# A change to a kernel

A Trainium2 kernel in Tile. Each change is traced through the code before it is run; then its result is given, and at the end why.

## The inputs

From the reference program:

~~~python
D_MODEL = 2048
BATCH = 1
SEQ = 256
DEPTH = 2
N_MIXERS = 3
ROPE_THETA = 500000.0
ROPE_FRACTION = 4
Q_BLOCK = 128
NORM_EPS = 1e-6
ADA_CHUNKS = 6
FFN_HIDDEN = -(-8 * D_MODEL // (3 * 256)) * 256
DA_HEADS = D_MODEL // 128
DA_QK_DIM = 64
DA_V_DIM = 2 * DA_QK_DIM
DA_Q_COLS = DA_HEADS * 2 * DA_QK_DIM
DA_IN = 2 * DA_Q_COLS + DA_HEADS * DA_V_DIM
SSD_INNER = 2 * D_MODEL
SSD_HEAD_DIM = 64
SSD_HEADS = SSD_INNER // SSD_HEAD_DIM
SSD_GROUPS = 8
SSD_HPG = SSD_HEADS // SSD_GROUPS
SSD_STATE = 128
SSD_CONV = 4
SSD_CHUNK = 128
SSD_CONV_DIM = SSD_INNER + 2 * SSD_GROUPS * SSD_STATE
SSD_IN = SSD_INNER + SSD_CONV_DIM + SSD_HEADS
SA_HEADS = D_MODEL // 128
SA_KV_HEADS = 4
SA_HEAD_DIM = 128
SA_REP = SA_HEADS // SA_KV_HEADS
IDX_HEADS = 16
IDX_DIM = 64
TOPK_MAX = 256
SA_IN = SA_HEADS * SA_HEAD_DIM + 2 * SA_KV_HEADS * SA_HEAD_DIM + IDX_HEADS * IDX_DIM + IDX_DIM + IDX_HEADS
kernel_name = 'hybrid_diffattn_ssd_dsa_block'
~~~

The reference program's inputs, by name, type and shape:

~~~text
x: float32 [1, 256, 2048]
c: float32 [1, 2048]
positions: int32 [1, 256]
norm1_g: float32 [2, 2048]
norm2_g: float32 [2, 2048]
ada_w: float32 [2, 2048, 12288]
ada_b: float32 [2, 12288]
ffn_w_gate_up: float32 [2, 2048, 11264]
ffn_w_down: float32 [2, 5632, 2048]
da_w_in: float32 [1, 2048, 6144]
da_w_out: float32 [1, 2048, 2048]
da_q_norm_g: float32 [1, 64]
da_k_norm_g: float32 [1, 64]
da_lambda_q1: float32 [1, 64]
da_lambda_k1: float32 [1, 64]
da_lambda_q2: float32 [1, 64]
da_lambda_k2: float32 [1, 64]
da_subln_g: float32 [1, 128]
ssd_w_in: float32 [1, 2048, 10304]
ssd_conv_w: float32 [1, 4, 6144]
ssd_conv_b: float32 [1, 6144]
ssd_dt_bias: float32 [1, 64]
ssd_a_log: float32 [1, 64]
ssd_d_skip: float32 [1, 64]
ssd_norm_g: float32 [1, 4096]
ssd_w_out: float32 [1, 4096, 2048]
sa_w_in: float32 [0, 2048, 4176]
sa_w_out: float32 [0, 2048, 2048]
sa_q_norm_g: float32 [0, 128]
sa_k_norm_g: float32 [0, 128]
sa_idx_k_norm_g: float32 [0, 64]
~~~

## The kernel

This version passes the check below. Parts that the changes do not touch are left out, as marked.

~~~python
import math
from collections import deque
from contextlib import ExitStack
import concourse.bass as bass
import concourse.tile as tile
from concourse import mybir
from concourse.bass_isa import ReduceOp
from concourse.masks import make_identity
from concourse._compat import with_exitstack
F32 = mybir.dt.float32
F32R = mybir.dt.float32r
BF16 = mybir.dt.bfloat16
I32 = mybir.dt.int32
AF = mybir.ActivationFunctionType
ALU = mybir.AluOpType
AX = mybir.AxisListType
PSUM = bass.MemoryType.PSUM
D = 2048
T = 256
F = 5632
EPS = 1e-6
NEG = -1.0e30
INV_FREQ = [1.0, 0.1939227432012558, 0.03760603070259094, 0.007292664609849453,
            0.0014142135623842478, 0.00027424818836152554, 5.3182957344688475e-05,
            1.0313385246263351e-05]
LAMBDA_INIT = 0.8 - 0.6 * math.exp(-0.3 * 0)
RAW_BUFS = 7
W_BUFS = 4
RIPE = 1
PACE = 4
EPI = 3
ADA_UNITS = 140
PIECES = {
# ... lines 34 to 40 left out
GRANULES = [(0, 256), (256, 256), (512, 512), (1024, 512), (1536, 512)]
LAG = 2
class Laid:
    def __init__(self, ap, name, rows, layer=0):
        self.ap, self.pieces = ap, PIECES[name]
        self.at, n = {}, 0
        for col, w in self.pieces:
            self.at[col] = n, w
            n += w
        self.width = n
        self.base = layer * rows * n
    def unit(self, row, col, n):
        at, w = self.at[col]
        assert w == n and row % 256 == 0
        return bass.AP(tensor=self.ap.tensor, offset=self.ap.offset + self.base + row * self.width + 256 * at,
                       ap=[[2 * n, 128], [1, 2 * n]])
def lay(w, name):
    import numpy as np
    parts = []
    for m in w:
        blocks = [m[:, c:c + n].reshape(-1, 2, 128, n).transpose(0, 2, 1, 3).reshape(m.shape[0] // 256, -1)
                  for c, n in PIECES[name]]
        parts.append(np.concatenate(blocks, axis=1).reshape(-1))
    return np.ascontiguousarray(np.concatenate(parts)[None, :])
def lay_mods(w):
    import numpy as np
    parts = []
    for v, kt, n in ((0, 4, 256), (1, 4, 256), (2, 8, 128)):
        for f in range(v * D, v * D + D, n):
            parts.append(w[:, f:f + n].reshape(16 // kt, kt, 128, n).transpose(0, 2, 1, 3).reshape(-1))
    return np.ascontiguousarray(np.concatenate(parts)[None, :])
def two_pi_parts():
    r = 2.0 * math.pi
    c1 = math.floor(r * 512.0) / 512.0
    r -= c1
    c2 = math.floor(r * 2.0 ** 21) / 2.0 ** 21
    r -= c2
    c3 = math.floor(r * 2.0 ** 33) / 2.0 ** 33
    return c1, c2, c3, r - c3
@with_exitstack
def block_kernel(ctx: ExitStack, tc: tile.TileContext, x, c, positions, norm1_g, norm2_g, ada_w, ada_b,
# ... lines 82 to 92 left out
        def __init__(self, engine, key, cost):
            self.engine, self.key, self.cost = engine, key, cost
        def __getattr__(self, name):
            fn = getattr(self.engine, name)
            def issue(dst, *a, **k):
                load[self.key] += self.cost(dst, a, k)
                return fn(dst, *a, **k)
            return issue
    def columns(ap):
        n = 1
        for d in ap.shape[1:]:
            n *= d
        return n
    pe = Metered(pe, "pe", lambda d, a, k: columns(d) * (0.42 if a and a[0].dtype == F32R else 0.84) + 3)
    dve = Metered(dve, "dve", lambda d, a, k: columns(d) * 1.04 + 65)
    const = ctx.enter_context(tc.tile_pool(name="const", bufs=1))
    rawp = ctx.enter_context(tc.tile_pool(name="rawp", bufs=RAW_BUFS))
    wp = ctx.enter_context(tc.tile_pool(name="wp", bufs=W_BUFS))
    actp = ctx.enter_context(tc.tile_pool(name="actp", bufs=4))
    rowp = ctx.enter_context(tc.tile_pool(name="rowp", bufs=1))
    t2 = ctx.enter_context(tc.tile_pool(name="t2", bufs=4))
    sm = ctx.enter_context(tc.tile_pool(name="sm", bufs=16))
    psum = ctx.enter_context(tc.tile_pool(name="psum", bufs=4, space=PSUM))
    ctx.enter_context(tc.manual_schedule())
    def bank(tag):
        return psum.tile([128, 512], F32, tag=tag, name=tag, bufs={"mm": 4, "wk": 3, "po": 1}[tag])
    def tmp(name="tmp"):
        return t2.tile([128, 512], F32, tag="t2", name=name)
    def small(n, name="sm"):
        return sm.tile([128, 8], F32, tag="sm", name=name)[:, :n]
    def small128(name):
        return t2.tile([128, 512], F32, tag="t2", name=name)[:, :128]
    def bcast(ap1, n):
        return bass.AP(tensor=ap1.tensor, offset=ap1.offset, ap=[[0, 128], [1, n]])
# ... lines 127 to 131 left out
    ripe = deque()
    ada = {"rate": 0.0, "acc": 0.0}
    free = {"wk": 3, "po": 1, "epi": EPI, "e0": 3, "e1": 1, "on": 1}
    def take(what, n=1):
        while free[what] < n:
            yield
        free[what] -= n
    def give(what, n=1):
        free[what] += n
    active = []
    pending = deque()
    def start(gen):
        if next(gen, StopIteration) is not StopIteration:
            active.append(gen)
        return gen
    gap = {"n": 0}
    hurry = []
    def step_all():
        for g in list(active):
            if next(g, StopIteration) is StopIteration:
                active.remove(g)
        gap["n"] -= 1
        if pending and gap["n"] <= 0 and pending[0][0]():
            _, g, n = pending.popleft()
            gap["n"] = n
            if next(g, StopIteration) is not StopIteration:
                active.append(g)
    def room():
        if not ada.get("metered"):
            return True
        if max(load["dve"] + 1200.0 * len(ripe), load["dma"]) > load["pe"] + ada["metered"]:
            return False
        return True
    stream = deque()
    def tick():
# ... lines 167 to 172 left out
        for r in ripe:
            r[0] -= 1
        ada["acc"] = min(ada["acc"] + ada["rate"], 4.0)
        for k in ("dve", "dma"):
            load[k] = max(load[k], load["pe"] - 4000.0)
        while ada["acc"] >= 1.0 and jobs and room():
            jobs.popleft()()
            ada["acc"] -= 1.0
        if not jobs:
            ada["acc"] = 0.0
        step_all()
    def flush_jobs(left=0):
        while len(jobs) > left:
            jobs.popleft()()
            while ripe:
                ripe.popleft()[1]()
        while ripe:
            ripe.popleft()[1]()
    def flush_steps():
        while active or pending:
            step_all()
    def step_until(gen):
        while gen in active:
            step_all()
    def pop():
        kind, fn = fifo.popleft()
        if kind == "c":
            fn()
            return
        if waiting["u"] <= 1:
            low_parts()
        done = fn()
        waiting[kind] -= 1 if done is None else done
        if kind == "u":
            tick()
    def flush():
        low_parts()
        while fifo:
            pop()
    def call(fn):
        fifo.append(("c", fn))
    def split_unit(w, row, col, n, p=wp):
        raw = rawp.tile([128, 2, 512], F32, tag="raw", name="raw")
        load["dma"] += 1270.0
        sp.dma_start(raw.rearrange("p a n -> p (a n)")[:, :2 * n], w.unit(row, col, n))
        raw = raw.rearrange("p a n -> p (a n)")[:, :2 * n].rearrange("p (a n) -> p a n", n=n)
        wh = p.tile([128, 2, 512], F32R, tag="wh", name="wh", bufs=W_BUFS)
        wl = p.tile([128, 2, 512], F32R, tag="wl", name="wl", bufs=W_BUFS)
        act.copy(wh[:, :, :n], raw)
        low_parts()
        lagging.append(lambda: dve.tensor_tensor(wl[:, :, :n], raw, wh[:, :, :n].bitcast(F32),
                                                 op=ALU.subtract))
        return wh, wl
    def low_parts():
        while lagging:
            lagging.pop(0)()
    def push_unit(w, row, col, n, mm):
        while waiting["u"] >= limit["u"]:
            pop()
        u = split_unit(w, row, col, n)
        waiting["u"] += 1
        fifo.append(("u", lambda: mm(u)))
    def load_raw(ap):
        raw = rawp.tile([128, 2, 512], F32, tag="raw", name="raw").rearrange("p a n -> p (a n)")
        sp.dma_start(raw, ap)
        return raw
    def push_raw(ap, fn):
        while len(stream) > 3:
            stream.popleft()[1]()
        raw = load_raw(ap)
        stream.append([LAG, lambda: fn(raw)])
    def products(ps, hl, half, w, n, first, last):
        h, l = hl
        wh, wl = w
        for a in range(2):
            k = 2 * half + a
            pe.matmul(ps[:, :n], h[:, k, :], wh[:, a, :n], start=first and a == 0, stop=False)
            pe.matmul(ps[:, :n], h[:, k, :], wl[:, a, :n], start=False, stop=False)
            pe.matmul(ps[:, :n], l[:, k, :], wh[:, a, :n], start=False, stop=last and a == 1)
    def feature_products(bk, hl, half, w, n, first, last):
        h, l = hl
        wh, wl = w
        for a in range(2):
            k = 2 * half + a
            for v, m in ((wh, h), (wh, l), (wl, h)):
                for f in range(n // 128):
                    o = (f % 2) * 256
                    pe.matmul(bk()[f // 2][:, o:o + 256], v[:, a, f * 128:(f + 1) * 128],
                              m[:, k, :], start=first and a == 0 and v is wh and m is h and f % 2 == 0,
                              stop=last and a == 1 and v is wl, skip_group_check=True)
    class Banks:
        def __init__(self, tags=("mm", "mm")):
            self.tags = tags
            self.b = None
        def __call__(self):
            if self.b is None:
                self.b = [bank(t) for t in self.tags]
            return self.b
    tail = []
    def push_features(bk, hq, w, row, col, n, first, last):
        def run(u, half):
            feature_products(bk, hq(), half, u, n, first and half == 0, last and half == 1)
        for half in range(2):
            push_unit(w, row + half * 256, col, n, lambda u, half=half: run(u, half))
    def push_k4(bk, hq, w, row, col, n, first, last, keep=False, between=None):
        def run(u, half):
            def block(b):
                products(bk()[b], hq()[b], half, u, n, first and half == 0, last and half == 1)
            if keep:
                tail.append(block)
                return 0
            for b in range(2):
                block(b)
                if hurry and b == 0:
                    step_all()
            return 1
# ... lines 289 to 294 left out
    def act_tiles():
        return (actp.tile([128, 4, 256], F32R, tag="ah", name="ah"),
                actp.tile([128, 4, 256], F32R, tag="al", name="al"))
    def blocks(hl):
        return [tuple(t[:, :, b * 128:(b + 1) * 128] for t in hl) for b in range(2)]
    def split_act(parts):
        h, l = act_tiles()
        for at, src in parts:
            act.copy(at(h), src)
            dve.tensor_tensor(at(l), src, at(h).bitcast(F32), op=ALU.subtract)
        return blocks((h, l))
    ident = const.tile([128, 128], F32, name="ident")
    make_identity(nc, ident)
    class Columns:
        def __init__(self, groups, st, queue):
            self.groups = groups
            self.st = st
            for i, (_, aps) in enumerate(groups):
                r = 0
                for a in aps:
                    queue.dma_start(self.st[r:r + a.shape[0], i, :], a)
                    r += a.shape[0]
        def finish(self, i):
            t = self.groups[i][0]
            n = t.shape[1]
            ps = bank("wk")
            pe.transpose(ps[:, :n], self.st[:n, i, :], ident[:n, :n])
            dve.tensor_copy(t, ps[:, :n])
    gcols = const.tile([128, 65], F32, name="gcols")
    bias_cols = [const.tile([128, 64], F32, name=f"bias{l}") for l in range(2)]
    bias_rows = ada_b.rearrange("l (v k p) -> l v k p", v=6, p=128)
    crows = rowp.tile([16, 128], F32, tag="acc", name="crows", bufs=2)
    sp.dma_start(crows, c.rearrange("o (k p) -> (o k) p", p=128))
    cols0 = Columns([
# ... lines 329 to 332 left out
                    actp.tile([128, 8, 128], F32, tag="ah", name="stage"), act)
    xt = [const.tile([128, D], F32, name=f"x_{b}") for b in range(2)]
    xq = [[xt[b][:, q * 512:(q + 1) * 512] for q in range(4)] for b in range(2)]
    ones = const.tile([128, 1], F32, name="ones")
    pool.memset(ones, 1.0)
    neghalf = const.tile([128, 16], F32, name="neghalf")
# ... lines 339 to 342 left out
    subc = const.tile([128, 1], F32, name="subc")
    def rstd_of(ss, n, count, name, out=None):
        v = small(n, name) if out is None else out
        pool.tensor_scalar(v, ss, 1.0 / count, EPS, op0=ALU.mult, op1=ALU.add)
        pool.tensor_tensor(v, v, neghalf[:, :n], op=ALU.pow)
        return v
    ssq = [[const.tile([128, 4], F32, name=f"ssq_{l}_{b}") for b in range(2)] for l in range(2)]
    def square_sum(src, dst):
        j = tmp("junk")
        act.activation(j, src, AF.Square, accum_out=dst)
    mods = {}
    def ada_job(layer, vec, finish, gate=False):
        st = {}
        last = 16 if gate else 15
        def unit(hf, k):
            def run():
                col = vec * D + hf * 1024
                raw = rawp.tile([128, 2, 512], F32, tag="raw", name="raw")
                rv = raw.rearrange("p a n -> p (a n)")
                load["dma"] += 1270.0
                if k == 16:
                    sp.dma_start(rv, bcast(ada_b[layer, col:col + 1024], 1024))
                else:
                    sp.dma_start(rv, ada_w[layer, k * 128:(k + 1) * 128, col:col + 1024])
                def use():
                    if k == 0:
                        st["acc"] = rowp.tile([128, 1024], F32, tag="acc", name="acc", bufs=2)
                        dve.tensor_scalar(st["acc"], rv, cT[:, 0:1], None, op0=ALU.mult)
                    else:
                        acc = st["acc"]
                        dve.scalar_tensor_tensor(acc, rv, 1.0 / 128.0 if k == 16 else cT[:, k:k + 1], acc,
                                                 op0=ALU.mult, op1=ALU.add)
                    if k == last:
                        acc = st["acc"]
                        ripe.append([1, lambda: finish(acc, hf)])
                ripe.append([RIPE, use])
            return run
        for hf in range(2):
            for k in range(last + 1):
                jobs.append(unit(hf, k))
    sums = tc.dram_tile([2, 8, 128], F32, name="sums")
    def to_cols(acc, finish, hf):
        def steps():
            if ada.get("by_pool"):
                row = rowp.tile([128, D], F32, tag="gate", name="row")
# ... lines 388 to 398 left out
                yield
                finish(ps[:, :8])
                give("wk")
                return
# ... lines 403 to 406 left out
            yield
            finish(ps[:, :8])
            give("wk")
        active.append(steps())
    def fin_shift(key, bias):
        t = mods["T", key] = const.tile([128, 16], F32, name=f"sh{key}")
        def f(acc, hf):
            sl = slice(8 * hf, 8 * hf + 8)
            to_cols(acc, lambda ps: dve.tensor_tensor(t[:, sl], ps, bias[:, sl], op=ALU.add), hf)
        return f
    def fin_scale(key, bias, g):
        t = mods["S", key] = const.tile([128, 16], F32, name=f"sc{key}")
        def f(acc, hf):
            sl = slice(8 * hf, 8 * hf + 8)
            def finish(ps):
                dve.tensor_tensor(t[:, sl], ps, bias[:, sl], op=ALU.add)
                dve.scalar_tensor_tensor(t[:, sl], t[:, sl], 1.0, g[:, sl], op0=ALU.add, op1=ALU.mult)
            to_cols(acc, finish, hf)
        return f
    def fin_gate(key):
        def f(acc, hf):
            if hf == 0:
                mods["G", key] = rowp.tile([128, D], F32, tag="gate", name="gate")
            for i in range(2):
                o = hf * 1024 + i * 512
                pool.partition_all_reduce(mods["G", key][:, o:o + 512], acc[:, i * 512:(i + 1) * 512], 128,
                                          ReduceOp.add)
        return f
    class Norm:
        def __init__(self, par, S, Tm):
            self.par, self.S, self.Tm = par, S, Tm
            self.ps, self.r = {}, {}
            self.h, self.whole = {}, {}
        def rstd(self, b):
            s = small(1, "ssum")
            dve.tensor_reduce(s, ssq[self.par][b], axis=AX.X, op=ALU.add)
            self.r[b] = rstd_of(s, 1, D, "rstd")
        def scaled(self, b, q, on_dve=False):
            xn = tmp("xn")
            if on_dve:
                dve.tensor_scalar(xn, xq[b][q], self.r[b], None, op0=ALU.mult)
            else:
                act.mul(xn, xq[b][q], self.r[b])
            return xn
        def transposes(self, b, q, xn, tag="wk"):
            ps = bank(tag)
            for i in range(4):
                pe.transpose(ps[:, i * 128:(i + 1) * 128], xn[:, i * 128:(i + 1) * 128], ident)
            self.ps[b, q] = ps
        def finish(self, b, q, on_act=False, later=False):
            ps = self.ps.pop((b, q))
            hm = tmp("hm")
            if q not in self.whole:
                self.whole[q] = act_tiles()
                self.h[q] = blocks(self.whole[q])
            h, l = self.h[q][b]
            hm3 = hm.rearrange("p (k t) -> p k t", k=4)
            for a in range(2):
                for i in (2 * a, 2 * a + 1):
                    k = 4 * q + i
                    o, p = hm3[:, i, :], ps[:, i * 128:(i + 1) * 128]
                    if on_act:
                        act.activation(o, p, AF.Identity, bias=self.Tm[:, k:k + 1], scale=self.S[:, k:k + 1])
                    else:
                        dve.tensor_scalar(o, p, self.S[:, k:k + 1], self.Tm[:, k:k + 1],
                                          op0=ALU.mult, op1=ALU.add)
            for a in range(2):
                k2 = slice(2 * a, 2 * a + 2)
                act.copy(h[:, k2, :], hm3[:, k2, :])
            def low():
                for a in range(2):
                    k2 = slice(2 * a, 2 * a + 2)
                    dve.tensor_tensor(l[:, k2, :], hm3[:, k2, :], h[:, k2, :].bitcast(F32), op=ALU.subtract)
            if later:
                return low
            low()
        def push_q(self, q, w, col, n, bk, features=False, between=None):
            if features:
                push_features(bk, lambda: self.whole[q], w, q * 512, col, n, q == 0, q == 3)
            else:
                push_k4(bk, lambda: self.h[q], w, q * 512, col, n, q == 0, q == 3, between=between)
        def push(self, w, col, n, bk, features=False, after=None):
            for q in range(4):
                self.push_q(q, w, col, n, bk, features)
                if after and q == 1:
                    call(after)
    def ahead_unit(end, i):
        w, col, n = end["next"]
        end.setdefault("xs", []).append(split_unit(w, i * 256, col, n, end["xp"]))
    def cross(end, norm, w, col, n, bk, leave):
        resid, xs = end["resid"], end["xs"]
        def first(b, q, halves=(0, 1)):
            for i in halves:
                products(bk()[b], norm.h[q][b], i, xs[2 * q + i], n, q == 0 and i == 0, False)
# ... lines 501 to 512 left out
        tail.clear()
        norm.finish(0, 0)
        low = norm.finish(0, 1, True, True)
        xn2 = norm.scaled(0, 2)
        resid(1)
# ... lines 518 to 520 left out
        def scale():
            xn[0] = norm.scaled(1, 0, True)
            xn[1] = norm.scaled(1, 1)
        norm.push_q(2, w, col, n, bk, between=scale)
        first(0, 0)
        first(0, 1, (0,))
        norm.transposes(0, 2, xn2)
        norm.transposes(1, 0, xn[0])
        norm.transposes(1, 1, xn[1], "po")
        first(0, 1, (1,))
        norm.finish(1, 0)
        low = norm.finish(1, 1, True, True)
        low2 = norm.finish(0, 2, False, True)
        low()
        low2()
        low_parts()
        xn2 = norm.scaled(1, 2)
        xn3 = [norm.scaled(b, 3) for b in range(2)]
        first(1, 0)
        first(1, 1, (0,))
        norm.transposes(1, 2, xn2)
        first(1, 1, (1,))
        leave()
        norm.finish(1, 2, True)
        norm.transposes(0, 3, xn3[0])
        norm.transposes(1, 3, xn3[1], "po")
        norm.push_q(3, w, col, n, bk)
        norm.finish(0, 3)
        low_parts()
        norm.finish(1, 3, True)
    def residual(ps, b, ch, gate, par, final=False):
        t = tmp("res")
        dve.tensor_tensor(t, ps, gate[:, ch * 512:(ch + 1) * 512], op=ALU.mult)
        dve.tensor_tensor(xq[b][ch], xq[b][ch], t, op=ALU.add)
        if final:
            q = sp if ch == 3 else pool
            q.dma_start(out[0, b * 128:(b + 1) * 128, ch * 512:(ch + 1) * 512], xq[b][ch])
        else:
            square_sum(xq[b][ch], ssq[par][b][:, ch:ch + 1])
    def residuals(bk, ch, key, par, final=False, blocks=(0, 1)):
        for b in blocks:
            residual(bk()[b], b, ch, mods["G", key], par, final)
    ph = ExitStack()
    dc = ph.enter_context(tc.tile_pool(name="dc", bufs=1))
    op_ = ph.enter_context(tc.tile_pool(name="op", bufs=8))
    pha = ExitStack()
    dp = pha.enter_context(tc.tile_pool(name="dp", bufs=1))
    for b in range(2):
        sp.dma_start(xt[b], x[0, b * 128:(b + 1) * 128, :])
    wide = rowp.tile([128, D], F32, tag="gate", name="junk")
    rx = []
    def row_scale(b):
        s = small(1, "ssum")
        act.activation(wide, xt[b], AF.Square, accum_out=s)
        rx.append(rstd_of(s, 1, D, "rstd"))
# ... lines 576 to 578 left out
    cT = const.tile([128, 16], F32, name="cT")
    act.activation(cT, ps[:, :16], AF.Silu)
    cT32 = dp.tile([128, 512], F32, name="cT32").rearrange("p (k m) -> p k m", m=32)
    dve.tensor_copy(cT32, cT[:, :, None].to_broadcast([128, 16, 32]))
    row_scale(1)
    c32m = dp.tile([128, 128], F32, name="c32m")
    pool.memset(c32m, 1.0 / 32.0)
    gate0 = mods["G", "m0"] = rowp.tile([128, D], F32, tag="gate", name="gate")
    posi = dc.tile([128, 2], I32, name="posi")
    pool.dma_start(posi, positions.rearrange("o (b t) -> t (o b)", t=128))
    gbs, gcol = {}, {}
    for nm, g in (("q", q_g), ("k", k_g)):
        gbs[nm] = dc.tile([128, 16], F32, name=f"gb{nm}")
        pool.dma_start(gbs[nm], bcast(g[0], 16))
        gcol[nm] = dc.tile([128, 1], F32, name=f"gc{nm}")
        for cc in range(2):
            pool.dma_start(gcol[nm][64 * cc:64 * cc + 64, :], g[0].rearrange("(d o) -> d o", o=1))
    lv = dp.tile([128, 512], F32, tag="on", name="lv", bufs=1)[:, :256].rearrange("p (i d) -> p i d", d=64)
    for i, v in enumerate((lq1, lk1, lq2, lk2)):
        pool.dma_start(lv[:, i, :], bcast(v[0], 64))
    ls = dc.tile([128, 2], F32, name="ls")
    def rotary_tables():
        posf = dc.tile([128, 2], F32, name="posf")
        dve.tensor_copy(posf, posi)
        ang = dc.tile([128, 2, 8], F32, name="ang")
        for i in range(8):
            dve.tensor_scalar(ang[:, :, i], posf, INV_FREQ[i], None, op0=ALU.mult)
        lm = tmp("lm")[:, :128].rearrange("p (i d) -> p i d", i=2)
        dve.tensor_tensor(lm, lv[:, 0:4:2, :], lv[:, 1:4:2, :], op=ALU.mult)
        dve.tensor_reduce(ls, lm, axis=AX.X, op=ALU.add)
        yield
        parts = two_pi_parts()
        trig = []
        for name, off in (("sin", 0.0), ("cos", 0.25)):
            t = dc.tile([128, 2, 8], F32, name=name)
            kk = dc.tile([128, 2, 8], F32, name=name + "k")
            kh = dc.tile([128, 2, 8], F32, name=name + "h")
            dve.tensor_scalar(kk, ang, 1.0 / (2.0 * math.pi), off, op0=ALU.mult, op1=ALU.add)
            dve.tensor_scalar(kk, kk, 1.5 * 2.0 ** 23, None, op0=ALU.add)
            dve.tensor_scalar(kk, kk, -1.5 * 2.0 ** 23, None, op0=ALU.add)
            dve.tensor_scalar(kh, kk, 1.5 * 2.0 ** 35, None, op0=ALU.add)
            dve.tensor_scalar(kh, kh, -1.5 * 2.0 ** 35, None, op0=ALU.add)
            dve.tensor_tensor(kk, kk, kh, op=ALU.subtract)
            yield
            src = ang
            for p in parts[:3]:
                dve.scalar_tensor_tensor(t, kh, -p, src, op0=ALU.mult, op1=ALU.add)
                dve.scalar_tensor_tensor(t, kk, -p, t, op0=ALU.mult, op1=ALU.add)
                src = t
            dve.tensor_tensor(kk, kk, kh, op=ALU.add)
            dve.scalar_tensor_tensor(t, kk, -parts[3], t, op0=ALU.mult, op1=ALU.add)
            if off:
                dve.tensor_scalar(t, t, math.pi / 2, None, op0=ALU.add)
            dve.tensor_scalar(t, t, 3.14159, -3.14159, op0=ALU.min, op1=ALU.max)
            trig.append(t)
            yield
        sin, cos = trig
        act.activation(sin, sin, AF.Sin)
        act.activation(cos, cos, AF.Sin)
        act.activation(ls, ls, AF.Exp)
        yield
        dve.tensor_tensor(nlam, ls[:, 1:2], ls[:, 0:1], op=ALU.subtract)
        dve.tensor_scalar(nlam, nlam, -LAMBDA_INIT, None, op0=ALU.add)
        for nm, sc in (("q", 0.125), ("k", 1.0)):
            gb, gc = gbs[nm], gcol[nm]
            A = dc.tile([128, 2, 16], F32, name=f"A{nm}")
            Bt = dc.tile([128, 2, 16], F32, name=f"B{nm}")
            g1 = gb[:, None, 0:8].to_broadcast([128, 2, 8])
            g2 = gb[:, None, 8:16].to_broadcast([128, 2, 8])
            dve.tensor_tensor(A[:, :, 0:8], cos, g1, op=ALU.mult)
            dve.tensor_tensor(A[:, :, 8:16], cos, g2, op=ALU.mult)
            dve.tensor_tensor(Bt[:, :, 0:8], sin, g2, op=ALU.mult)
            dve.tensor_scalar(Bt[:, :, 0:8], Bt[:, :, 0:8], -1.0, None, op0=ALU.mult)
            dve.tensor_tensor(Bt[:, :, 8:16], sin, g1, op=ALU.mult)
            tabs[nm] = (A, Bt)
            for cc in range(2):
                dve.memset(gc[64 * cc:64 * cc + 16, :], 1.0)
            if sc != 1.0:
                dve.tensor_scalar(gc, gc, sc, None, op0=ALU.mult)
            yield
    tabs = {}
    nlam = dc.tile([128, 1], F32, name="nlam")
    negm = []
    for qb in range(2):
        m = dc.tile([128, 512], BF16, name=f"negm{qb}")
        pool.memset(m, 0.0)
        for k0 in range(128 * qb, 512, 128 * (qb + 1)):
            mk = m[:, k0:k0 + 128]
            pool.affine_select(out=mk, in_=mk, pattern=[[-1, 128]], compare_op=ALU.is_ge, fill=NEG,
                               base=0, channel_multiplier=1)
        negm.append(m)
    identb = dc.tile([128, 128], BF16, name="identb")
    dve.tensor_copy(identb, ident)
    S0 = const.tile([128, 16], F32, name="S0")
    T0 = const.tile([128, 16], F32, name="T0")
    xT = [dp.tile([128, 4, 256], F32, tag=t, name=f"x{t}", bufs=2) for t in ("qT", "qT", "kT", "kT")]
    whole, hq = {}, {}
    def turn_x(q, b):
        xn = tmp("xn")
        dve.tensor_scalar(xn, xq[b][q], rx[b], None, op0=ALU.mult)
        ps = bank("wk")
        for i in range(4):
            pe.transpose(ps[:, i * 128:(i + 1) * 128], xn[:, i * 128:(i + 1) * 128], ident)
        act.copy(xT[q][:, :, b * 128:(b + 1) * 128], ps.rearrange("p (k t) -> p k t", k=4))
    def modulate(gi):
        f, n = GRANULES[gi]
        hms = []
        for k in range(f // 128, (f + n) // 128, 2):
            q, half = k // 4, k % 4 // 2
            if q not in whole:
                whole[q] = act_tiles()
                hq[q] = blocks(whole[q])
            hm = tmp("hm").rearrange("p (k t) -> p k t", k=2)
            hms.append((k // 2, whole[q], slice(2 * half, 2 * half + 2), hm))
            for i in range(2):
                dve.tensor_scalar(hm[:, i, :], xT[q][:, 2 * half + i, :], S0[:, k + i:k + i + 1],
                                  T0[:, k + i:k + i + 1], op0=ALU.mult, op1=ALU.add)
        yield
        for _, (h, l), k2, hm in hms:
            act.copy(h[:, k2, :], hm)
        yield
        for at, (h, l), k2, hm in hms:
            dve.tensor_tensor(l[:, k2, :], hm, h[:, k2, :].bitcast(F32), op=ALU.subtract)
            made_halves.add(at)
    made_halves = set()
    def item(vec, f, u):
        at = ((vec * 8 + f // 256) * 4 + u) * 131072
        return bass.AP(tensor=ada_m.tensor, offset=ada_m.offset + at, ap=[[1024, 128], [1, 1024]])
    def sums_of(vec, f, n, tag):
        st, items = {}, []
        def use(raw, sub, u):
            if sub == 0 and u == 0:
                st["ps"] = bank(tag)
            o = sub * 256
            for a in range(4):
                k = 4 * u + a
                pe.matmul(st["ps"][32 * a:32 * a + 32, o:o + 256], cT32[:, k, :], raw[:, a * 256:(a + 1) * 256],
                          start=(u == 0), stop=(u == 3), tile_position=(0, 32 * a), skip_group_check=True)
            if u == 3 and o + 256 == n:
                st["sb"] = tmp("adasb")
                act.copy(st["sb"][:, :n], st["ps"][:, :n])
        for sub in range(n // 256):
            for u in range(4):
                items.append((item(vec, f + 256 * sub, u), lambda raw, sub=sub, u=u: use(raw, sub, u)))
        return st, items
    def granule(gi):
        f, n = GRANULES[gi]
        sl = slice(f // 128, (f + n) // 128)
        nk = n // 128
        out_ = []
        for vec in range(2):
            st, items = sums_of(vec, f, n, ("po", "wk")[vec])
            def finish(vec=vec, st=st):
                ps2 = bank("wk")
                for i in range(nk):
                    pe.matmul(ps2[:, i:i + 1], st["sb"][:, i * 128:(i + 1) * 128], c32m[:, 0:1], start=True, stop=True)
                t = S0 if vec else T0
                dve.tensor_tensor(t[:, sl], ps2[:, :nk], b_cols[0, vec][:, sl], op=ALU.add)
                if vec:
                    dve.scalar_tensor_tensor(t[:, sl], t[:, sl], 1.0, n1c[0][:, sl], op0=ALU.add, op1=ALU.mult)
                    active.append(modulate(gi))
            out_ += [(it, None) for it in items[:-1]] + [(items[-1], finish)]
        return out_
    gate = {"next": 0, "raws": []}
    def gate_load():
        c = gate["next"]
        if c < 16 and not gate["raws"]:
            gate["next"] += 1
            for u in range(2):
                at = (64 + 2 * c + u) * 131072
                gate["raws"].append(load_raw(bass.AP(tensor=ada_m.tensor, offset=ada_m.offset + at,
                                                     ap=[[1024, 128], [1, 1024]])))
    def gate_sum():
# ... lines 752 to 763 left out
        def steps():
            yield
            pe.matmul(ps[:, 128:256], c32m, sb, start=True, stop=True, skip_group_check=True)
            yield
            o = slice(c * 128, c * 128 + 128)
            dve.tensor_tensor(gate0[:, o], gate0[:, o], ps[:, 128:256], op=ALU.add)
        active.append(steps())
    oT = [[] for _ in range(4)]
    wi = da_in[0]
# ... lines 773 to 775 left out
    def epilogue(nm, dst, n, src):
# ... lines 777 to 798 left out
        for b in range(2):
            rt = dp.tile([128, 8, 16], F32, tag="rt", name="rt", bufs=2)
# ... lines 801 to 822 left out
    def complete(n):
        hg, i = keys[n]
        if i == 2:
            ready[n] = part[n]
            return
        def steps():
            while hg >= 2 and begun[hg - 2] < 3:
                yield
            nm = "qk"[i]
            dst = dp.tile([128, 4, 256], F32, tag=f"{nm}T", name=f"{nm}T", bufs=2)
            yield from epilogue(nm, dst, n, part[n])
        start(steps())
# ... lines 835 to 838 left out
    def attend(hg, qb, heads):
# ... lines 840 to 927 left out
        on = dp.tile([128, 512], F32, tag="on", name="on", bufs=1)
# ... lines 929 to 940 left out
        oh = op_.tile([128, 4, 128], F32R, tag="oh", name="oh")
        ol = op_.tile([128, 4, 128], F32R, tag="ol", name="ol")
        act.activation(oh, ps3, AF.Copy, scale=subc)
        dve.scalar_tensor_tensor(ol, ps3, subc, oh.bitcast(F32), op0=ALU.mult, op1=ALU.subtract)
        give("wk")
        oT[hg].append((oh, ol))
    for hg in range(4):
        for qb, heads in ((0, (0, 1, 2, 3)), (1, (0, 1)), (1, (2, 3))):
            pending.append((lambda hg=hg: index[hg, 0] in ready and index[hg, 1] in ready,
                            attend(hg, qb, heads), PACE))
    rq = [[dc.tile([128, 8], F32, name=f"rq{hg}_{b}") for b in range(2)] for hg in range(4)]
    hold = {}
    def put_aside(n, bk):
        hg, i = keys[n]
        fresh = n not in part
        if fresh:
            tag = ("oh", "ol", "v")[i]
            part[n] = [(dp if i == 2 else op_).tile([128, 4, 128], F32, tag=tag, name=f"part{tag}",
                                                    bufs=8).rearrange("p a n -> p (a n)") for b in range(2)]
        for b in range(2):
            if fresh:
                act.copy(part[n][b], bk[b])
            else:
                dve.tensor_tensor(part[n][b], part[n][b], bk[b], op=ALU.add)
    def push_step(n, half, first, last):
        hg, i = keys[n]
        if first:
            hold[n] = Banks()
        bk, q = hold[n], half // 2
        def run(u):
            assert half in made_halves
            for b in range(2):
                products(bk()[b], hq[q][b], half % 2, u, 512, first, last)
                if hurry and b == 0:
                    step_all()
        push_unit(wi, half * 256, i * D + hg * 512, 512, run)
        if last:
            call(lambda: put_aside(n, bk()))
    A, B = 6, 12
    order = [(n, 0) for n in range(A)] + [(n, 0) for n in range(A, B)]
    order += [(n, 1) for n in range(B - 1, A - 1, -1)]
    order += [(0, 1), (1, 1), (0, 2), (0, 3), (1, 2), (1, 3)]
    order += [(n, h) for n in range(2, A) for h in (1, 2, 3)]
    order += [(n, h) for n in range(A - 1, -1, -1) for h in (4, 5)]
    order += [(n, h) for n in range(A) for h in (6, 7)]
    order += [(n, h) for n in range(A, B) for h in (2, 3, 4, 5, 6, 7)]
    def stays(at):
        n, others = order[at][0], set()
        for m, _ in order[at + 1:]:
            if m == n:
                return len(others) < 2
            others.add(m)
        return False
    first = granule(0)
    raws = [load_raw(it[0]) for it, _ in first[:6]]
    turn_x(0, 0)
    for i in range(8):
        if i == 2:
            turn_x(0, 1)
        if i == 6:
            for k in range(3):
                cols0.finish(k)
            dve.tensor_scalar(subc, gcols[:, 64:65], 1.0 - LAMBDA_INIT, None, op0=ALU.mult)
        first[i][0][1](raws[i])
        if i < 2:
            raws.append(load_raw(first[6 + i][0][0]))
    for _, finish in first:
        if finish:
            finish()
    while active:
        step_all()
    ada_job(0, 3, fin_shift("f0", b_cols[0, 3]))
    ada_job(0, 4, fin_scale("f0", b_cols[0, 4], n2c[0]))
    todo = deque()
    for gi in range(1, 5):
        todo.extend(granule(gi))
    def ada_items(n):
        for _ in range(n):
            if todo:
                (ap, use), finish = todo.popleft()
                push_raw(ap, use)
                if finish:
                    stream.append([LAG + 1, finish])
    open_ = set()
    pace = 0.0
    for at, (n, half) in enumerate(order):
        pace += 4 / 3
        if at > 1 and pace >= 2:
            ada_items(2)
            pace -= 2
        if at == 2:
            call(lambda: active.append(rotary_tables()))
        if at in (3, 4, 6, 7, 9, 10):
            call(lambda i=2 + (at - 3) // 3 * 2 + at % 3: turn_x(i // 2, i % 2))
        if at == 40:
            sp.dma_start(gate0, bcast(ada_b[0, 2 * D:3 * D], D))
        if at == 12:
            call(lambda: ada.update(rate=0.25))
        if at == 36:
            call(lambda: ada.update(rate=0.75))
        last = not stays(at)
        push_step(n, half, n not in open_, last)
        open_.add(n)
        if last:
            open_.discard(n)
            if not any(m == n for m, _ in order[at + 1:]):
                call(lambda n=n: complete(n))
        if at >= 60 and half in (2, 5):
            call(gate_load)
        if at >= 60 and half in (4, 7):
            call(gate_sum)
    wo = da_out[0]
    call(lambda: hurry.append(1))
    bks = {ch: Banks() for ch in range(4)}
    rest = Banks(("wk", "wk"))
    end = {"next": (ffn_gu[0], 0, 512)}
    aside = [xq[0][2], xq[0][3]]
    def until_output(g):
        while len(oT[g]) < 2:
            step_all()
    def keep_sum():
        for b in range(2):
            act.copy(aside[b], bks[0]()[b])
    def read_x(b, qs):
        for q in qs:
            pool.dma_start(xq[b][q], x[0, b * 128:(b + 1) * 128, q * 512:(q + 1) * 512])
    def add_sums(ch):
        assert gate["next"] == 16 and not gate["raws"], gate["next"]
        if ch == 2:
            flush_jobs()
        for b in range(2):
            ps = (bks[ch] if ch else rest)()[b]
            if ch == 0:
                dve.tensor_tensor(aside[b], aside[b], ps, op=ALU.add)
                ps = aside[b]
            residual(ps, b, ch, mods["G", "m0"], 1)
        if ch == 0:
            read_x(0, (2, 3))
    def attention_over():
        flush_steps()
        hurry.clear()
        read_x(1, range(4))
        pha.close()
        phx = end["phx"] = ExitStack()
        end["xp"] = phx.enter_context(tc.tile_pool(name="xp0", bufs=1))
    for ch, g in [(ch, g) for ch in range(3) for g in range(3)]:
        if ch == 0:
            call(lambda g=g: until_output(g))
        push_k4(bks[ch], lambda g=g: oT[g], wo, g * 512, ch * 512, 512, g == 0, g == 2 and ch == 0,
                between=(lambda: call(gate_sum)) if ch < 2 else None)
        if ch < 2:
            call(gate_load)
        if (ch, g) == (0, 2):
            call(keep_sum)
# ... lines 1095 to 1101 left out
    def leave_da():
        end["phx"].close()
        ph.close()
    def dump(end):
        flush()
        for b in range(2):
            for t in tail:
                t(b)
            end["resid"](b)
        end["leave"]()
        for b in range(2):
            sp.dma_start(out[0, b * 128:(b + 1) * 128, :], xt[b])
    end.update(resid=lambda b: residuals(bks[3], 3, "m0", 1, blocks=(b,)), leave=leave_da)
    if upto == "da":
        dump(end)
        return
    def ffn(layer, end, first_jobs, final):
# ... lines 1119 to 1123 left out
        def enter():
            end["leave"]()
            if layer == 0:
                ssd_consts()
            st["low"] = low.enter_context(tc.tile_pool(name=f"low{layer}", bufs=1))
            st["top"] = top.enter_context(tc.tile_pool(name=f"top{layer}", bufs=1))
            first_jobs()
            ada.update(rate=len(jobs) / 164, metered=0, by_pool=True)
        aT = []
        def gate_done(bk, sg):
            for b in range(2):
                t = tmp("sg")
                act.activation(t, bk()[b], AF.Silu)
                sg.append(t)
        def up_done(j, bk, sg):
            for b in range(2):
                dve.tensor_tensor(sg[b], sg[b], bk()[b], op=ALU.mult)
            def rest():
                yield
                t = st["top" if j < 6 else "low"].tile([128, 4, 256], F32, name=f"aT_{j}")
                for b in range(2):
                    ps = bank("wk")
                    for i in range(4):
                        pe.transpose(ps[:, i * 128:(i + 1) * 128], sg[b][:, i * 128:(i + 1) * 128], ident)
                    act.copy(t[:, :, b * 128:(b + 1) * 128], ps.rearrange("p (k t) -> p k t", k=4))
                aT.append(t)
            active.append(rest())
        hl = {}
        def split(j):
            hl[j] = split_act([(lambda t, a=a: t[:, 2 * a:2 * a + 2, :], aT[j][:, 2 * a:2 * a + 2, :])
                               for a in range(2)])
# ... lines 1155 to 1168 left out
        def down():
            flush_jobs()
            ada_job(layer, 5, fin_gate(key), gate=True)
            ada["rate"] = 34 / 72
        def free_top():
            top.close()
            if not final:
                phx = ExitStack()
                nxt["xp"] = phx.enter_context(tc.tile_pool(name=f"xp{layer + 1}", bufs=1))
                nxt["leave"] = lambda: (phx.close(), low.close())
# ... lines 1179 to 1205 left out
    H = {}
    def ssd_consts():
        const2 = ctx.enter_context(tc.tile_pool(name="const2", bufs=1))
        for nm, n in (("cw0", 96), ("cw1", 96), ("cb", 80), ("dsk", 64), ("aneg", 64), ("dtb", 64)):
            H[nm] = const2.tile([128, n], F32, name=nm)
    def ssd_load():
        cwv = conv_w[0].rearrange("w (k p) -> (w k) p", p=128)
        H["cols"] = Columns([(H["cw0"], [cwv[0:96]]), (H["cw1"], [cwv[96:192]]),
                             (H["cb"], [conv_b[0].rearrange("(k p) -> k p", p=128),
                                        ssd_ng[0].rearrange("(k p) -> k p", p=128)])],
                            rawp.tile([128, 8, 128], F32, tag="raw", name="stage"), pool)
        for nm, v in (("dsk", d_skip), ("aneg", a_log), ("dtb", dt_bias)):
            act.dma_start(H[nm], bcast(v[0], 64))
    def ssd_finish():
        for i in range(3):
            H["cols"].finish(i)
        act.activation(H["aneg"], H["aneg"], AF.Exp)
        dve.tensor_scalar(H["aneg"], H["aneg"], -1.0, None, op0=ALU.mult)
    def jobs0():
        ada_job(1, 0, fin_shift("m1", b_cols[1, 0]))
        ada_job(1, 1, fin_scale("m1", b_cols[1, 1], n1c[1]))
        ada_job(1, 3, fin_shift("f1", b_cols[1, 3]))
        ada_job(1, 4, fin_scale("f1", b_cols[1, 4], n2c[1]))
# ... lines 1229 to 1233 left out
    S = {}
    norm = Norm(0, mods["S", "m1"], mods["T", "m1"])
    acd = tc.dram_tile([64, 256], F32, name="acd")
    def enter():
        end["leave"]()
        S["y0"] = ph.enter_context(tc.tile_pool(name="y0", bufs=1))
        sd = phd.enter_context(tc.tile_pool(name="sd", bufs=1, side="right"))
        S["cb"] = sd.tile([128, 8, 384], F32, name="cb")
        for nm in ("dt", "acum"):
            S[nm] = sd.tile([128, 2, 64], F32, name=nm)
        for nm in ("toend", "eac1"):
            S[nm] = sd.tile([128, 64], F32, name=nm)
        S["gp"] = phd.enter_context(tc.tile_pool(name="gp", bufs=1, side="right"))
        bp = S["bp"] = phb.enter_context(tc.tile_pool(name="bp", bufs=1, side="right"))
        S["all1"] = bp.tile([128, 128], F32, name="all1")
        pool.memset(S["all1"], 1.0)
        tri = S["tri"] = bp.tile([128, 128], F32, name="tri")
# ... lines 1251 to 1253 left out
        S["bc"] = bp.tile([128, 16, 256], F32, name="bc")
        ada_job(1, 2, fin_gate("m1"), gate=True)
        ada.update(rate=0.0)
    def tap(j, ct):
        t = H[f"cw{j // 2}"]
        i = (j % 2) * 48 + ct
        return t[:, i:i + 1]
    def conv_tile(src, d, ct):
        act.activation(d, src, AF.Identity, bias=H["cb"][:, ct:ct + 1], scale=tap(3, ct))
        for j in range(3):
            m = 3 - j
            dve.scalar_tensor_tensor(d[:, m:], src[:, :256 - m], tap(j, ct), d[:, m:], op0=ALU.mult, op1=ALU.add)
    def conv_features(banks, n, dst, cts):
        for k in range(n):
            conv_tile(banks[k // 2][:, (k % 2) * 256:(k % 2) * 256 + 256], dst[:, k, :], cts + k)
            yield
        act.activation(dst, dst, AF.Silu)
        yield
# ... lines 1272 to 1275 left out
        def transposes(p):
            ps = bank("wk")
            for i in range(min(2, n - p)):
                for b in range(2):
                    pe.transpose(ps[:, i * 256 + b * 128:i * 256 + (b + 1) * 128],
                                 dst[:, p + i, b * 128:(b + 1) * 128], ident)
            return ps
# ... lines 1283 to 1295 left out
    def step_sizes(ps):
        bp, dt, acum = S["bp"], S["dt"], S["acum"]
        xr, e, z, z2, s = [bp.tile([128, 2, 64], F32, name=f"dt_{i}") for i in range(5)]
# ... lines 1299 to 1338 left out
        at = bp.tile([64, 256], F32, name="at")
# ... lines 1340 to 1343 left out
    def state_products():
# ... lines 1345 to 1358 left out
        S["y1"] = ph.enter_context(tc.tile_pool(name="y1", bufs=1))
        S["gq"] = phq.enter_context(tc.tile_pool(name="gq", bufs=1, side="right"))
        load_decay(0)
        yield
    def hb(ap):
        return ap[:, :, None].to_broadcast([128, 8, 64])
    def h3(ap):
        return ap.rearrange("p (h d) -> p h d", d=64)
    def x_steps(g, banks):
        gp, h0 = S["gp"], 8 * g
        xc = gp.tile([128, 4, 256], F32, tag="xc", name="xc")
        yield from conv_features(banks, 4, xc, 4 * g)
        for b in range(2):
# ... lines 1372 to 1376 left out
            if b == 0:
                while g and ("done", g - 1) not in S:
                    yield
                xdt = S["xdt", g] = gp.tile([128, 2, 512], F32, tag="xdt", name="xdt")
                xsd = S["xsd", g] = gp.tile([128, 2, 512], F32, tag="xsd", name="xsd")
# ... lines 1382 to 1384 left out
    def load_decay(g):
        abc = S["abc", g] = S["gq"].tile([128, 8, 256], F32, tag="abc", name="abc")
        sp.dma_start(abc, bass.AP(tensor=acd.tensor, offset=acd.offset + 8 * g * 256,
                                  ap=[[0, 128], [256, 8], [1, 256]]))
    def y_steps(g, banks):
# ... lines 1390 to 1392 left out
        sz = S["gq"].tile([128, 2, 512], F32, tag="sz", name="sz")
# ... lines 1394 to 1404 left out
        def masked(b):
            cbd = cb[:, g, 0:128] if b == 0 else cb[:, g, 256:384]
            dve.tensor_tensor(dec[b], dec[b], cbd[:, None, :].to_broadcast([128, 8, 128]), op=ALU.mult)
        def intra(b):
            py = bank("wk")
            for h in range(8):
                pe.matmul(py[:, h * 64:(h + 1) * 64], dec[b][:, h, :], xdt[:, b, h * 64:(h + 1) * 64],
                          start=True, stop=True)
            return py
# ... lines 1414 to 1419 left out
        yield
        while xg[g] in active:
            yield
        xdt, xsd = S["xdt", g], S["xsd", g]
# ... lines 1424 to 1457 left out
        yT = S["yT", g] = S["y0" if g < 4 else "y1"].tile([128, 2, 4, 128], F32, name=f"yT{g}")
# ... lines 1459 to 1488 left out
                def then():
                    yield from last
                    yield from state_products()
# ... lines 1492 to 1496 left out
    def split(cp, g):
        if g == 7 and cp == 0:
            flush_steps()
        hl[cp, g] = split_act([(lambda t, b=b: t[:, :, b * 128:(b + 1) * 128], S["yT", g][:, b]) for b in range(2)])
    call(lambda: ada.update(rate=len(jobs) / ADA_UNITS))
    for g in range(8):
        bk = Banks()
        norm.push(wi, 4096 + g * 512, 512, bk, True)
        def take_x(g=g, bk=bk):
            if g:
                step_until(xg[g - 1])
            xg[g] = start(x_steps(g, bk()))
# ... lines 1509 to 1511 left out
        def take_z(g=g, bk=bk):
            yg[g] = start(y_steps(g, bk()))
# ... lines 1514 to 1516 left out
    def free_work():
        phq.close()
        phd.close()
        phx = ExitStack()
        nxt["xp"] = phx.enter_context(tc.tile_pool(name="xp_s", bufs=1))
        nxt["leave"] = lambda: (phx.close(), ph.close())
# ... lines 1523 to 1553 left out
_INS = ['x', 'c', 'positions', 'norm1_g', 'norm2_g', 'ada_w', 'ada_b', 'ada_m', 'ffn_w_gate_up', 'ffn_w_down',
# ... lines 1555 to 1557 left out
def kernel(**inputs):
# ... lines 1559 to 1563 left out
    for name in _INS:
# ... lines 1565 to 1571 left out
        args.append(nc.dram_tensor(f"in_{name}", a.shape, mybir.dt.from_np(a.dtype), kind="ExternalInput").ap())
    o = nc.dram_tensor("out_0", (1, T, D), F32, kind="ExternalOutput").ap()
# ... lines 1574 to 1578 left out
~~~

## The check

Each version is built for the chip and then run in the instruction-level simulator with its race detector on. The run must end, and the outputs must be finite and agree with the reference within bounds. A version can fail by a data race, a semaphore race, a deadlock, NaN or inf, wrong values, a read of memory that it has not written, or a refusal by the build. The simulator fills memory that was never written with NaN and refuses most reads of bytes that still belong to an earlier tile. Tile gives a tile its slot at its first write; tiles of one tag take their slots in the order in which the code first writes them, while other ready work may be reordered; a deadlock over slots is found when the kernel is built. The race detector takes semaphore waits and drains, with what follows from them, as order. Queue order serves between TensorE's matmuls and transposes, except in the row-tile case below; on another engine it does not order a compute instruction's write after an earlier compute instruction's read, whatever the distance. It also counts as data races, when nothing orders them, two engines on one PSUM bank and 32-partition quadrant, reads included; two matmuls from different row tiles of one tiling mode into one bank and quadrant; and two Pool instructions in which different Q7 cores both read or both write the same 16 partitions, the cores being counted from each operand's start partition. A wait on an engine's compute instruction covers its earlier compute instructions. Most reads of SBUF or PSUM bytes last written under another tensor's name are refused, padding included.

## Change 1, to the kernel above

~~~diff
--- before.py
+++ after.py
@@ -676,6 +676,7 @@
     def turn_x(q, b):
         xn = tmp("xn")
         dve.tensor_scalar(xn, xq[b][q], rx[b], None, op0=ALU.mult)
+        yield
         ps = bank("wk")
         for i in range(4):
             pe.transpose(ps[:, i * 128:(i + 1) * 128], xn[:, i * 128:(i + 1) * 128], ident)
@@ -993,10 +994,12 @@
         return False
     first = granule(0)
     raws = [load_raw(it[0]) for it, _ in first[:6]]
-    turn_x(0, 0)
+    for _ in turn_x(0, 0):
+        pass
     for i in range(8):
         if i == 2:
-            turn_x(0, 1)
+            for _ in turn_x(0, 1):
+                pass
         if i == 6:
             for k in range(3):
                 cols0.finish(k)
@@ -1004,9 +1007,9 @@
         first[i][0][1](raws[i])
         if i < 2:
             raws.append(load_raw(first[6 + i][0][0]))
-    for _, finish in first:
-        if finish:
-            finish()
+        if i == 5:
+            first[3][1]()
+    first[7][1]()
     while active:
         step_all()
     ada_job(0, 3, fin_shift("f0", b_cols[0, 3]))
@@ -1025,19 +1028,19 @@
     pace = 0.0
     for at, (n, half) in enumerate(order):
         pace += 4 / 3
-        if at > 1 and pace >= 2:
+        if at > 3 and pace >= 2:
             ada_items(2)
             pace -= 2
-        if at == 2:
+        if at == 14:
             call(lambda: active.append(rotary_tables()))
         if at in (3, 4, 6, 7, 9, 10):
-            call(lambda i=2 + (at - 3) // 3 * 2 + at % 3: turn_x(i // 2, i % 2))
+            call(lambda i=2 + (at - 3) // 3 * 2 + at % 3: active.append(turn_x(i // 2, i % 2)))
         if at == 40:
             sp.dma_start(gate0, bcast(ada_b[0, 2 * D:3 * D], D))
         if at == 12:
             call(lambda: ada.update(rate=0.25))
-        if at == 36:
-            call(lambda: ada.update(rate=0.75))
+        if at in (36, 48, 72):
+            call(lambda r={36: 0.7, 48: 0.4, 72: 0.9}[at]: ada.update(rate=r))
         last = not stays(at)
         push_step(n, half, n not in open_, last)
         open_.add(n)
~~~

### Trace

1. The hunks, in order.
- Hunk 1 (`turn_x`): a `yield` goes between the `dve.tensor_scalar` that fills `xn` (pool `t2`, tag `t2`, 4 slots) and `ps = bank("wk")` (PSUM, 3 slots). `turn_x` becomes a generator.
- Hunk 2: the two startup calls become loops that exhaust the generator.
- Hunk 3: the loop `for _, finish in first` goes. `first[3][1]()` now runs at the end of trip i=5, and `first[7][1]()` after the loop. This touches T0, S0, one "wk" bank per call, and the bias and norm columns.
- Hunk 4: `ada_items` starts at `at > 3`; `rotary_tables` moves from 2 to 14; queued `turn_x` calls are appended to `active`; the `ada` rates change.

2. Indices of `first`. `GRANULES[0]` is (0, 256), so `sums_of` has n//256 = 1 sub and 4 values of u, giving 4 items per vec. `out_ += [(it, None) for it in items[:-1]] + [(items[-1], finish)]` gives 8 entries, with finishes at 3 (vec 0) and 7 (vec 1). `first[i][0][1]` is `use`, and `first[3][1]` is the vec 0 finish. No call goes to None, and each finish still runs once.

3. Is `st["sb"]` ready at the early finish? For vec 0, trip i=3 has u=3 and o+256 = 256 = n, so `act.copy(st["sb"][:, :n], st["ps"][:, :n])` is issued in trip 3. The finish in trip 5 reads it afterwards. `c32m` was set by `pool.memset(c32m, 1.0 / 32.0)` well before. Both matmul operands are written.

4. What else does the vec 0 finish read? Its second part is `dve.tensor_tensor(t[:, sl], ps2[:, :nk], b_cols[0, vec][:, sl], op=ALU.add)`, with t = T0, sl = 0:2 and vec = 0. So the question is who writes `b_cols[0, 0]`, and when. The definition of `b_cols` is in lines left out (339 to 342), but the printed storage is `bias_cols = [const.tile([128, 64], F32, name=f"bias{l}") for l in range(2)]`. Width 64 is four vectors of 16 columns, which matches the printed uses of keys 0, 1, 3 and 4 with a layer index. `bias_rows` is the DRAM view of `ada_b` by layer and vector, ready for loading.

5. The writer. `cols0 = Columns([...` stages DRAM rows into `st`; its constructor only issues DMAs into the stage tile. The column tile itself is written only in `finish(i)`: `pe.transpose(ps[:, :n], self.st[:n, i, :], ident[:n, :n])`, then `dve.tensor_copy(t, ps[:, :n])`. The group list is left out, but `for k in range(3): cols0.finish(k)` fits exactly the three column tiles printed around it: `gcols`, `bias0` and `bias1`. No printed line writes a bias tile another way.

6. The order by hand.
- Trip 0: `use` of item 0 (vec 0, u=0).
- Trip 2: `turn_x(0, 1)` drained, then item 2.
- Trip 3: item 3, then the copy to `sb`.
- Trip 4: item 4 opens the vec 1 bank.
- Trip 5: item 5 (vec 1, u=1), then `if i == 5: first[3][1]()`. This issues two matmuls into `ps2` and the add that reads `b_cols[0, 0][:, 0:2]`.
- Trip 6: `if i == 6:` runs `cols0.finish(0..2)`, which is the first write of the bias columns.
- Trip 7: item 7 and its copy; then the vec 1 finish.

The vec 0 add is therefore traced one trip before the tile it reads is first written. In the earlier code both finishes ran after the whole loop, behind trip 6.

7. Can reordering save it? Dependencies come from the order in which the code writes the accesses. A read traced first sees no earlier writer, so no wait on the later `tensor_copy` arises; the later write must instead follow the read. Both are also DVE instructions. The trace-time order is fixed by the Python loop, and `finish` for vec 0 is not a generator, so all of it runs at the call. Nothing defers the add.

8. Could the omitted lines 576 to 578 run `cols0.finish` earlier? They stand just before `cT`, which reads `ps[:, :16]`, so they must provide that bank from `crows`. The unchanged trip 6 runs `finish` over range(3), so the visible code places the column write there, and the `subc` scale, which needs `gcols`, follows it in the same block. An earlier hidden write cannot be excluded from print alone, but nothing suggests one.

9. The vec 1 finish: `b_cols[0, 1]`, `n1c[0]` and S0 are read after trip 6, and `st["sb"]` of vec 1 after trip 7. That one closes. `modulate(0)` is appended here and reads T0[:, 0:2], which would carry the value from step 4 into both modulated halves.

10. "wk" banks in the startup: `turn_x(0, 1)` takes one in trip 2, vec 1 holds one from trip 4 to trip 7, `ps2` takes one in trip 5, and three `finish` calls follow in trip 6. Vec 1 pins one slot; the others are each released after a DVE or ACT read, so two free slots serve the short users. No wait on vec 1's bank arises as long as slots come from the free pool.

11. The generator `turn_x` in `active`: `xn` is held across one step only, the bank is taken after the yield, and bank, transposes and copy run in the same resume. `turn_x(1, 0)`, queued at 3, finishes within about two ticks. `modulate(1)` needs `xT[1]`; its items now begin at `at > 3`, and its finish comes after 8 items more plus the lag, so the margin shrinks little. For granule 2, with 16 items, the queued turns at 6 and 7 lie ahead. The body of `tick` is partly left out, so exact trips are not counted.

12. `rotary_tables` at 14 instead of 2: its tables serve `epilogue` (partly left out) after `complete(n)`, called only when a column block's last half is pushed, far beyond `at` 14. `tabs` is filled over a handful of steps. The `ada` rates alter pacing only; the visible assertions on `gate` do not depend on them.

13. Weighing. Steps 10 to 12 raise possible timing effects only. Step 6 is met on every schedule: the DVE add for T0 columns 0 and 1 reads bias columns whose only printed writer is issued in the following trip. Those bytes would hold the simulator's NaN fill, or the tile would have no written contents at all. The first failure is expected to be this read of unwritten memory, ahead of any NaN reaching an output.

Verdict before the run: it reads memory that it has not written, or goes out of bounds (chance of passing: 4 in 100).

### Result

The version read memory that it had not written, or went out of bounds.

~~~text
RuntimeError: Attempt to read data for sbuf tensor bias0_87 (id: 8) accessed memory that's uninitialized
~~~

## Trying a fix

Step 6 found it: `bias0_87` is the `bias0` column tile, read by `first[3][1]()` in trip 5 before `cols0.finish` writes it in trip 6. The repair must trace the read after that write; ending trip 6 with the finish keeps it early and leaves the column work in place.

~~~diff
--- before.py
+++ after.py
@@ -1008,5 +1008,5 @@
         if i < 2:
             raws.append(load_raw(first[6 + i][0][0]))
-        if i == 5:
+        if i == 6:
             first[3][1]()
     first[7][1]()
~~~

Trip 6 now writes the bias columns, runs item 6, and only then reads `b_cols[0, 0]`, so the add has an earlier writer. Vec 1 still pins one "wk" bank, but the three column banks and `ps2` are short users of the other two. The queued turns and later pacing remain the risk: by `at` 9 the item pace has caught up with the old one, and half 2 is first used at 20. Left-out lines keep some doubt. Chance of passing: 88 in 100.

The patched version passed the check.

The pass confirms that the read came too early and that issuing it after the column finishes cures the fault. The finish gives up one trip of its earliness but still precedes item 7; by the printed order, moving the column finishes to trip 5, ahead of the call, would keep it, but that was not tried. The message names `bias0`; that `b_cols[0, 0]` is a part of it stands in left-out lines. The pass proves no other hunk alone, and the patched version was not run on a chip.

## Why change 1 failed

The rule, from the code and the stated check: a read must be issued after the write that fills its bytes, since a later write gives it nothing to wait for. Before the change, both finishes followed the whole loop, hence trip 6 and its column writes. By the code's order a chip would also be harmed: T0 columns 0 and 1 would take stale SBUF bytes and feed `modulate`; not run.

The trace in hindsight. Step 6 decided it. Steps 4, 5 and 8 inferred the `bias0` mapping and the absence of an earlier write without sight of the left-out lines; the message and the pass bear both out. Step 11 is false twice. "`modulate(1)` needs `xT[1]`": `GRANULES[1]` is (256, 256), k = 2 and 3, so q = 0 and it reads `xT[0]`, filled at startup. "For granule 2 ... the queued turns at 6 and 7 lie ahead": granule 2 has k = 4 to 7, q = 1, so it needs the turns at 3 and 4; those at 6 and 7 fill `xT[2]`, for granule 3. Step 9's "both modulated halves" holds only of the `h` and `l` parts: `GRANULES[0]` gives k = 0 alone, so `modulate(0)` makes one half, index 0. The pacing doubts of steps 10 to 12 are closed for the simulator by the patched version, which keeps those edits.

To carry over. When a deferred finish is pulled into a startup loop, list every operand it reads and check that each one's first write is issued ahead of it, in an earlier trip or earlier in the same one, including setup calls gated on the loop index.
